# A change to a kernel

A Trainium2 kernel in Tile for eight cores. Each change is traced through the code before it is run; then its result is given, and at the end why.

## The inputs

From the reference program:

~~~python
D_MODEL = 2048
BATCH = 1
SEQ = 256
DEPTH = 2
HEAD_DIM = 128
ROT_DIM = HEAD_DIM // 4
ROPE_THETA = 500000.0
NORM_EPS = 1e-6
D_FF = 4 * D_MODEL
D_PLE = 256
N_A_LAYERS = DEPTH // 2
N_B_LAYERS = DEPTH - N_A_LAYERS
QBLOCK = 128
NEG_INF = -1e30
FORCE_SCORE = 1e9
TINY = 1e-20
DILATED_GROUPS = ((128, 1), (512, 4), (2048, 16))
HEADS_PER_GROUP_A = D_MODEL // (2 * HEAD_DIM)
NSA_HEADS = D_MODEL // HEAD_DIM
NSA_KV_GROUPS = 4
CMP_LEN = 32
CMP_STRIDE = 16
CMP_HIDDEN = 2 * HEAD_DIM
SLC_LEN = 64
SLC_TOP_N = 16
WIN_LEN = 512
N_NSA_BRANCH = 3
kernel_name = "yoco_dilated_nsa_hybrid"
_drawn_inputs = setup_float32
def setup_float32(seed: int = 0) -> dict:
    key = jax.random.key(0)
    ks = jax.random.split(key, 24)
    f32 = jnp.float32
    def nrm(k, shape, fan_in, scale=1.0):
        return jax.random.normal(k, shape, f32) * (scale * fan_in ** -0.5)
    def gain(k, shape):
        return 1.0 + 0.02 * jax.random.normal(k, shape, f32)
    GA = len(DILATED_GROUPS)
    a_in_cols = 3 * GA * HEADS_PER_GROUP_A * HEAD_DIM
    a_out_rows = HEADS_PER_GROUP_A * HEAD_DIM
    b_q_cols = NSA_HEADS * HEAD_DIM + N_NSA_BRANCH * NSA_HEADS
    kv_cols = 6 * NSA_KV_GROUPS * HEAD_DIM
    return {
        "x": jax.random.normal(ks[0], (BATCH, SEQ, D_MODEL), f32),
        "p": jax.random.normal(ks[1], (DEPTH, BATCH, SEQ, D_PLE), f32),
        "a_w_in": nrm(ks[2], (N_A_LAYERS, D_MODEL, a_in_cols), D_MODEL),
        "a_w_out": nrm(ks[3], (N_A_LAYERS, a_out_rows, D_MODEL), a_out_rows),
        "b_w_qg": nrm(ks[4], (N_B_LAYERS, D_MODEL, b_q_cols), D_MODEL),
        "b_w_out": nrm(ks[5], (N_B_LAYERS, NSA_HEADS * HEAD_DIM, D_MODEL), NSA_HEADS * HEAD_DIM),
        "kv_norm_g": gain(ks[6], (D_MODEL,)),
        "w_kv_shared": nrm(ks[7], (D_MODEL, kv_cols), D_MODEL),
        "cmp_pe_k": 0.1 * jax.random.normal(ks[8], (CMP_LEN, HEAD_DIM), f32),
        "cmp_w1_k": nrm(ks[9], (CMP_LEN * HEAD_DIM, CMP_HIDDEN), CMP_LEN * HEAD_DIM),
        "cmp_w2_k": nrm(ks[10], (CMP_HIDDEN, HEAD_DIM), CMP_HIDDEN, 2.0),
        "cmp_pe_v": 0.1 * jax.random.normal(ks[11], (CMP_LEN, HEAD_DIM), f32),
        "cmp_w1_v": nrm(ks[12], (CMP_LEN * HEAD_DIM, CMP_HIDDEN), CMP_LEN * HEAD_DIM),
        "cmp_w2_v": nrm(ks[13], (CMP_HIDDEN, HEAD_DIM), CMP_HIDDEN, 2.0),
        "attn_norm_g": gain(ks[14], (DEPTH, D_MODEL)),
        "mlp_norm_g": gain(ks[15], (DEPTH, D_MODEL)),
        "mlp_w1": nrm(ks[16], (DEPTH, D_MODEL, D_FF), D_MODEL),
        "mlp_w2": nrm(ks[17], (DEPTH, D_FF, D_MODEL), D_FF, 0.5),
        "ple_norm_g": gain(ks[18], (DEPTH, D_MODEL)),
        "ple_w_gate": nrm(ks[19], (DEPTH, D_MODEL, D_MODEL), D_MODEL),
        "ple_w_proj": nrm(ks[20], (DEPTH, D_PLE, D_MODEL), D_PLE, 0.5),
        "final_norm_g": gain(ks[21], (D_MODEL,)),
    }
def setup_float32(seed=0):
    import zlib
    import numpy as np
    out = dict(_drawn_inputs(seed))
    spreads = {}
    factors = {'kv_norm_g': 6.148,
     'cmp_pe_k': 4.098,
     'attn_norm_g': 6.448,
     'mlp_norm_g': 3.634,
     'ple_norm_g': 64.0,
     'final_norm_g': 7.596,
     'cmp_pe_v': 8.0}
    for name, (base, spread) in spreads.items():
        noise = np.random.default_rng([zlib.crc32(name.encode()), seed]).standard_normal(out[name].shape)
        drawn = base * np.exp(spread * noise) if base else spread * noise
        out[name] = __import__('jax').numpy.asarray(drawn.astype(out[name].dtype))
    for name, factor in factors.items():
        out[name] = (out[name] * factor).astype(out[name].dtype)
    return out
def setup_inputs():
    return {k: jnp.asarray(v).astype(jnp.bfloat16) for k, v in setup_float32(0).items()}
~~~

## The kernel

This version passes the check below. Parts that the changes do not touch are left out, as marked.

~~~python
import ml_dtypes
import numpy as np
import concourse.bass as bass
from concourse import mybir
C8 = ("core_a", "core_b", "hbm")
F32 = mybir.dt.float32
BF = mybir.dt.bfloat16
F16 = mybir.dt.float16
ACTF = mybir.ActivationFunctionType
OP = mybir.AluOpType
AX = mybir.AxisListType
ET = mybir.EngineType
NEG = -1e30
EPS = 1e-6
TINY = 1e-20
QS = 128.0 ** -0.5
GELU_C = float(np.sqrt(2.0 / np.pi))
def input_shard_spec():
    col = (None, None, C8)
    return {
        "a_w_out": col,
        "mlp_w1": col,
# ... lines 23 to 35 left out
def _rope_tab(pos):
    inv = (np.float32(500000.0) ** (-np.arange(16, dtype=np.float32) * np.float32(2.0 / 32))).astype(np.float32)
    ang = (pos.astype(np.float32)[:, None] * inv[None, :]).astype(np.float32)
    c, s = np.cos(ang), np.sin(ang)
    return np.concatenate([c, c], 1).astype(np.float32), np.concatenate([-s, s], 1).astype(np.float32)
# ... lines 41 to 54 left out
    def m(t, s, g):
        ok = t >= s
        if g == 0:
            ok = ok & (t - s <= 128)
        elif g == 1:
            ok = ok & ((t - s) % 4 == 0)
        elif g == 2:
            ok = ok & ((t - s) % 16 == 0)
        return np.where(ok, 0.0, NEG)
# ... lines 64 to 98 left out
LOOK = 0.3
OFF_TRI = 768
OFF_OK = 896
OFF_CMP = (898, 914)
A, B = 0, 1
EST = {
# ... lines 105 to 229 left out
    'A53': (1.06, 0.00),
    'B41': (0.37, 1.44),
    'A54': (1.17, 0.00),
    'B42': (0.00, 0.36),
    'A55': (1.36, 0.00),
    'B43': (0.12, 0.43),
    'A56': (1.06, 2.99),
    'B44': (0.53, 2.50),
    'A57': (1.06, 0.00),
    'B45': (1.49, 1.89),
    'A58': (1.06, 0.00),
    'A59': (1.06, 0.00),
    'A60': (1.06, 0.00),
    'B46': (1.16, 0.00),
    'B47': (1.06, 2.23),
    'A61': (1.06, 0.00),
    'A62': (1.06, 0.00),
    'A63': (1.06, 0.00),
    'A64': (1.06, 1.78),
    'B48': (1.06, 0.00),
    'B49': (0.24, 0.00),
    'B50': (1.16, 0.00),
    'B51': (1.06, 0.00),
    'A65': (0.53, 0.50),
    'B52': (1.06, 0.00),
    'A66': (0.53, 0.65),
    'B53': (1.06, 0.00),
    'A67': (0.61, 2.96),
    'B54': (1.06, 0.00),
    'B55': (1.36, 0.00),
    'A68': (1.19, 0.00),
    'A69': (1.06, 4.50),
    'B56': (1.17, 0.79),
    'B57': (1.06, 0.00),
    'B58': (1.06, 0.00),
    'B59': (1.06, 0.00),
    'A70': (0.00, 0.00),
    'A71': (0.00, 0.00),
    'B60': (1.06, 0.00),
    'B61': (1.06, 0.00),
    'B62': (1.06, 0.00),
    'B63': (1.06, 0.00),
    'B64': (1.06, 0.00),
    'B65': (0.53, 2.09),
    'B66': (0.53, 0.98),
    'B67': (0.61, 0.33),
    'B68': (1.14, 0.00),
    'B69': (1.06, 4.50),
    'B70': (0.00, 0.00),
    'B71': (0.00, 0.00),
}
class K:
    def __init__(self, tc, ins, outs, pool, psum):
        self.tc, self.nc, self.ins, self.outs = tc, tc.nc, ins, outs
        self.pool, self.psum = pool, psum
        self.loads = []
        self.n = 0
        self.stage = "head"
        self.tag = "H"
        self.done = {}
        self.fresh = []
        self.wps = None
    def nm(self, s):
        self.n += 1
        return f"{s}_{self.stage}x{self.tag}_{self.n}"
    def ps(self, shape, dt=F32):
        return self.psum.tile(shape, dt, tag="ps", name=self.nm("ps"), bufs=5)
    def ps2(self, shape, dt=F32):
        return self.psum.tile(shape, dt, tag="ps2", name=self.nm("ps2"), bufs=1)
    def sb(self, shape, dt, tag, bufs=1):
        return self.pool.tile(shape, dt, tag=tag, name=self.nm(tag), bufs=bufs)
    def const(self, shape, dt, name):
        return self.pool.tile(shape, dt, tag=name, name=name, bufs=1)
    def ld(self, out, in_, depth=None):
        d = self.nc.sync.dma_start(out=out, in_=in_)
        if depth is not None and len(self.loads) >= depth:
            self.tc.add_manual_dep(
                d.ins, self.loads[-depth].ins.name,
                mybir.DependencyInfo(mybir.DependencyClass.Sync, mybir.DependencyReason.DATA),
                reason="bound the loads in flight")
        self.loads.append(d)
        return d
    def bcast(self, out, in_, pat, a2a=False):
        cc = self.cc
        sem = cc.sems[self.semi]
        self.semi += 1
        kw = {"rearrange": pat} if a2a else {"repeat": pat}
        inc = cc.remote_dma_broadcast_einops(out, in_, remote_sem=sem, **kw)
        return lambda: cc.wait_inc(sem, inc, acquire=[out])
    def warm(self, gap, w=None):
        n = int((0.75 * gap - 0.2) / 0.3)
        w = self.ident if w is None else w
        if n < 1:
            return
        if self.wps is None:
            self.wps = self.psum.tile([128, 4, 128], F32, tag="warm", name="warm_0", bufs=1)
        for _ in range(n):
            self.nc.tensor.matmul(self.wps[:], w, w.unsqueeze(1).to_broadcast([128, 4, 128]), start=True, stop=True)
    def event(self, name, extra=0.0):
        self.fresh.append((name, extra))
def _interleave(k, actors):
    t = 0.0
    live = [dict(name=n, ready=r, rank=p, gen=g, need=(), cls=0, i=0) for n, r, p, g in actors]
    while live:
        cand = []
        for a in live:
            if all(e in k.done for e in a["need"]):
                cand.append((max([t, a["ready"]] + [k.done[e] for e in a["need"]]), a))
        first = min(c[0] for c in cand)
        start, a = min(((s, a) for s, a in cand if s <= first + 0.15), key=lambda c: (c[1]["cls"], c[1]["rank"]))
        end = start + EST.get(f"{a['name']}{a['i']}", (0.0, 0.0))[0]
        for s2, a2 in cand:
            if a2["cls"] < a["cls"] or (a2["cls"] == a["cls"] and a2["rank"] < a["rank"]):
                if s2 < end and s2 - start <= LOOK * (end - s2):
                    start, a = s2, a2
                    end = start + EST.get(f"{a['name']}{a['i']}", (0.0, 0.0))[0]
        k.warm(start - t)
        k.tag = f"{a['name']}{a['i']}"
        a["i"] += 1
        _i0 = k.nc.next_id()
        try:
            r = next(a["gen"])
        except StopIteration:
            live.remove(a)
            r = (0.0, 0.0)
        dur, lat = EST.get(k.tag, r[:2])
        print('LOG',k.tag,k.stage,round(start,2),dur,lat,_i0,k.nc.next_id())
        t = start + dur
        a["ready"] = t + lat
        a["need"] = r[2] if len(r) > 2 else ()
        a["cls"] = r[3] if len(r) > 3 else 0
        for name, extra in k.fresh:
            k.done[name] = t + extra
        k.fresh.clear()
def kernel(tc, ins, outs):
    with (
        tc.sbuf_pool(name="sb", bufs=1) as pool,
        tc.psum_pool(name="ps", bufs=1) as psum,
        tc.manual_schedule(engines={ET.PE, ET.Activation, ET.DVE, ET.SP}),
    ):
        _build(K(tc, ins, outs, pool, psum))
def _build(k):
    tc, nc, ins, outs = k.tc, k.nc, k.ins, k.outs
    mm, tr, act, dve, pl = nc.tensor.matmul, nc.tensor.transpose, nc.scalar, nc.vector, nc.gpsimd
    pid = nc.sync.partition_id()
    pidv = nc.vector.partition_id()
    cf_np, cr_np, cm_np, id_np, pcf_np, pch_np = _tables()
    cf_d, cr_d, cm_d, id_d = (nc.inline_tensor(t, n) for t, n in ((cf_np, "tab_cf"), (cr_np, "tab_cr"), (cm_np, "tab_cm"), (id_np, "tab_id")))
    pcf_d, pch_d = nc.inline_tensor(pcf_np, "tab_pcf"), nc.inline_tensor(pch_np, "tab_pch")
    RB = [[k.const([128, 2080], F16, f"rb{X}{i}") for i in range(3)] for X in range(2)]
    kvrecv = [k.const([128, 24, 128], F16, f"kvr{X}") for X in range(2)]
    strecv = [[k.const([8, 128], F32, f"st{X}{i}") for i in range(2)] for X in range(2)]
    cmprecv = [k.const([128, 8, 32], F32, f"cmpr{X}") for X in range(2)]
    shared = [t[:] for row in RB for t in row] + [t[:] for t in kvrecv + cmprecv] + [t[:] for row in strecv for t in row]
    ident_t = k.const([128, 128], BF, "ident")
    ident = k.ident = ident_t[:]
    gin = k.const([56, 128], BF, "gin")
    x = ins["x"][0]
    xb = [RB[1][1][:, 0:2048].bitcast(BF), RB[1][2][:, 0:2048].bitcast(BF)]
    k.ld(xb[0][:, 0:1024], x[0:128, 0:1024])
    k.ld(ident, id_d[:, :])
    k.ld(gin[0:16, :], ins["attn_norm_g"][0].rearrange("(k p) -> k p", p=128))
    k.ld(xb[0][:, 1024:2048], x[0:128, 1024:2048])
    k.ld(xb[1], x[128:256, :])
    cold = k.const([128, 128], BF, "cold")
    dve.memset(cold[:], 1.0)
    k.warm(3.5, cold[:])
    a_in = ins["a_w_in"][0].rearrange("(k p) c -> p k c", p=128)
    w_in = k.sb([128, 16, 1024], BF, "slotA")
    w_in8 = k.sb([128, 16, 128], BF, "slotD")
    cf = k.const([128, 128], F32, "cf")
    cr = k.const([8, 128], F32, "cr")
    cm = k.const([128, 930], BF, "cm")
    xo = k.sb([128, 2, 256], BF, "htok", 2)
    for kk in range(16):
        k.ld(w_in[:, kk, :], a_in[:, kk, bass.ds(pid * 1024, 1024)])
    k.ld(cf[:], cf_d[:, :])
    k.ld(cm[:], cm_d[:, :])
    for q in range(4):
        k.ld(w_in8[:, 4 * q:4 * q + 4, :], a_in[:, 4 * q:4 * q + 4, bass.ds(pid * 128 + 8192, 128)], 4)
    k.ld(xo[:], x[:, bass.ds(pid * 256, 256)].rearrange("(t p) c -> p t c", p=128), 4)
# ... lines 411 to 414 left out
    DEP = 3
# ... lines 416 to 425 left out
    dve.memset(nhalf[:], -0.5)
    def rstd_col(ss, tag):
        ms = k.sb([128, 1], F32, tag + "ms", 2)
        dve.tensor_scalar(ms[:], ss, 1.0 / 2048, EPS, OP.mult, OP.add)
        r = k.sb([128, 1], F32, tag, 2)
        pl.tensor_tensor(r[:], ms[:], nhalf[:], OP.pow)
        return r
# ... lines 433 to 436 left out
    def gcol(i, c):
        return gT[:, 48 + 2 * i + c:49 + 2 * i + c]
    def bc(ap, shape):
        return ap.to_broadcast(shape)
    xgTh = [k.sb([128, 8, 256], F16, f"part{i}") for i in range(2)]
    for X in range(2):
        for hf in range(2):
# ... lines 444 to 450 left out
            else:
                for j in range(8):
                    act.mul(xgTh[1][:, j, X * 128:(X + 1) * 128], pt[:, j, :], gT[:, 8 + j:9 + j])
    rq = []
    for X in range(2):
        ss = k.sb([128, 1], F32, "ss0", 2)
        junk = k.sb([128, 2048], BF, "slotG")
        act.activation(junk[:], xb[X], ACTF.Square, accum_out=ss[:])
        r = rstd_col(ss[:], f"rq{X}")
        rq.append((r,))
    acc = [[k.ps([128, 4, 128]) for s in range(2)] for X in range(2)]
    def xgl(kk, X):
        return xgTh[kk // 8][:, kk % 8, X * 128:(X + 1) * 128]
    def qkv_mm(kk, X):
        for s in range(2):
            mm(acc[X][s][:], xgl(kk, X), w_in[:, kk, 512 * s:512 * s + 512], start=(kk == 0), stop=(kk == 15))
# ... lines 467 to 476 left out
    W = {}
    def load_w1(L, halves=(0, 1)):
        if 0 in halves:
            W["w1", L] = k.sb([128, 16, 1024], BF, "slotB")
        w1 = W["w1", L]
        s1 = ins["mlp_w1"][L].rearrange("(k p) c -> p k c", p=128)
        for c in halves:
            for q in range(8):
                if L == 0:
                    k.ld(w1[:, 2 * q:2 * q + 2, c * 512:c * 512 + 512], s1[:, 2 * q:2 * q + 2, c * 512:c * 512 + 512], 4)
                else:
                    k.ld(w1[:, 2 * q + c, :], s1[:, 2 * q + c, :], 3)
    def load_w2(L):
        w2 = k.sb([128, 8, 2048], BF, "slotA")
        s2 = ins["mlp_w2"][L].rearrange("(k p) c -> p k c", p=128)
        for q, z in [(i % 8, i // 8) for i in range(16)]:
                k.ld(w2[:, q, z * 1024:(z + 1) * 1024], s2[:, q, z * 1024:(z + 1) * 1024], 4 if L == 0 else 3)
                if L == 0 and q == 7 and z == 0:
                    load_p()
        W["w2", L] = w2
    def load_256(src, key, slot="slotG"):
        w = k.sb([128, 16, 256], BF, slot)
        s = src.rearrange("(k p) c -> p k c", p=128)
        for q in range(4):
            k.ld(w[:, 4 * q:4 * q + 4, :], s[:, 4 * q:4 * q + 4, :], 3)
        W[key] = w
    def load_p():
        t = k.sb([128, 8, 256], BF, "part1")
        W["p"], W["wp"] = [], []
        for L in range(2):
            pi, wp = t[:, 4 * L:4 * L + 2, :], t[:, 4 * L + 2:4 * L + 4, :]
            k.ld(pi, ins["p"][L, 0].rearrange("(t p) c -> p t c", p=128), DEP)
            k.ld(wp, ins["ple_w_proj"][L].rearrange("(k p) c -> p k c", p=128), DEP)
            W["p"].append(pi)
            W["wp"].append(wp)
# ... lines 512 to 539 left out
    def when_both(key, fn):
        cnt[key] = cnt.get(key, 0) + 1
        if cnt[key] == 2:
            fn()
    load_w1(0)
    def rbk(kk):
        o = (kk % 2) * 1024 + (kk // 2) * 128
        return slice(o, o + 128)
    KORD = [2 * r for r in range(8)] + [2 * r + 1 for r in range(8)]
    with tc.collective(replica_groups=[list(range(8))], shared_outs=shared, sems=64) as cc:
        k.cc, k.semi = cc, 0
        H = [dict() for _ in range(2)]
# ... lines 552 to 563 left out
        def vpass():
            for kk in range(16):
                k.stage = "V"
                for X in range(2):
                    mm(vacc[X][:], xgl(kk, X), w_in8[:, kk, :], start=(kk == 0), stop=(kk == 15))
                if kk % 4 == 3:
                    yield (0.53, 0.3)
            for X in range(2):
                act.mul(vtok[X][:, 2, :], vacc[X][:], rq[X][0][:])
            load_w2(0)
            k.event("V", 0.6)
        def fillers():
            yield (0.0, 0.0, ("V", "o0A"))
            k.stage = "fill"
            pt = k.ps([128, 56], BF)
            tr(pt[:], gin[:, :], ident[0:56, 0:56])
            act.copy(gT[:, 16:56], pt[:, 16:56])
            for X in range(2):
                k.stage = "fill"
                pt = k.ps([128, 2, 128], BF)
                for c in range(2):
                    tr(pt[:, c, :], xo[:, X, c * 128:(c + 1) * 128], ident)
                dve.tensor_copy(hT[X][:], pt[:])
                for c in range(2):
                    next_g(X, c, 0)
                k.event("hT" + "AB"[X])
                yield (0.2, 0, ("p_ok",) if X else ("o0B",))
            for L in range(2):
                k.stage = "fill"
                pt = k.ps([128, 2, 256], BF)
                for t in range(2):
                    for c in range(2):
                        tr(pt[:, c, t * 128:(t + 1) * 128], W["p"][L][:, t, c * 128:(c + 1) * 128], ident)
                pTs = k.sb([128, 2, 256], BF, "htok", 2)
                dve.tensor_copy(pTs[:], pt[:])
                yield (0.3, 0.6)
                k.stage = "fill"
                pp = k.ps([128, 2, 256])
                for c in range(2):
                    for j in range(2):
                        mm(pp[:, c, :], pTs[:, j, c * 128:(c + 1) * 128], W["wp"][L][:, j, :], start=(j == 0), stop=(j == 1))
                act.mul(pptok[L][:], pp[:], 0.5)
                yield (0.5, 0.6)
            k.event("pp")
            yield (0.0, 0.0, ("l1loads",))
            for key, g0 in (("kv", 16), ("q", 32)):
                w = W[key]
                W[key + "g"] = w[:].bitcast(F16)
                for kk in range(16):
                    if key == "kv" or kk % 2:
                        dve.tensor_scalar(W[key + "g"][:, kk, :], w[:, kk, :], gT[:, g0 + kk:g0 + kk + 1], None, OP.mult)
                    else:
                        act.mul(W[key + "g"][:, kk, :], w[:, kk, :], gT[:, g0 + kk:g0 + kk + 1])
                    if kk == 15:
                        k.event("w" + key, 0.6)
                    if kk % 2:
                        yield (0.0, 0.5)
            yield (0.0, 0.0, ("mlp2_0",))
            k.stage = "fill"
            pt = k.ps([128, 8], BF)
            tr(pt[:], W["pe_in"][:], ident[0:8, 0:8])
            act.copy(peT[:], pt[:])
            k.event("peT")
        def rope(src, dst, cos, sin, shape, tag):
            ta = k.sb(shape, F32, tag + "a")
            tb = k.sb(shape, F32, tag + "b")
            dve.tensor_tensor(tb[:, :, 0:16], src[:, :, 16:32], sin[:, :, 0:16], OP.mult)
            dve.tensor_tensor(tb[:, :, 16:32], src[:, :, 0:16], sin[:, :, 16:32], OP.mult)
            dve.tensor_tensor(ta[:], src[:, :, 0:32], cos, OP.mult)
            dve.tensor_tensor(dst[:, :, 0:32], ta[:], tb[:], OP.add)
        def next_g(X, c, gi):
            act.mul(hTg[X][:, c, :], hT[X][:, c, :], gcol(gi, c))
        def add_send(X, c, ps, gi, dst, key, dt=F16):
            hg = k.sb([128, 128], dt, "hg", 6)
            if gi is None:
                dve.tensor_tensor(hg[:], ps, hT[X][:, c, :], OP.add)
            else:
                dve.scalar_tensor_tensor(hg[:], ps, gcol(gi, c), hTg[X][:, c, :], OP.mult, OP.add)
            H[X][key, c] = k.bcast(dst[:, c * 1024:(c + 1) * 1024].rearrange("p (r f) -> p r f", r=8),
                                   hg[:], "R p f -> S p R f")
            dve.tensor_tensor(hT[X][:, c, :], ps, hT[X][:, c, :], OP.add)
        def sq_c(X, c):
            sq = k.sb([128, 128], BF, f"sq{X}", 2)
            act.activation(sq[:], hT[X][:, c, :], ACTF.Square)
            H[X]["sq", c] = sq
        def stat_send(X, i):
            pst = k.ps([1, 128])
            for c in range(2):
                mm(pst[:], ones_bf[:], H[X]["sq", c][:], start=(c == 0), stop=(c == 1))
            st = k.sb([1, 128], F32, "strow", 2)
            act.copy(st[:], pst[:])
            H[X]["wait_st"] = k.bcast(strecv[X][i % 2][:], st[:], "R p f -> S (R p) f")
        def stat_inv(X, i):
            H[X]["wait_st"]()
            pst = k.ps([128, 128])
            mm(pst[:], ones8[:], strecv[X][i % 2][:], start=True, stop=True)
            r = k.sb([128, 128], F32, f"rbc{X}")
            dve.tensor_scalar(r[:], pst[:], 1.0 / 2048, EPS, OP.mult, OP.add)
            dve.reciprocal(r[:], r[:])
            H[X]["rbc"] = r
        def stat_col(X, i):
            H[X]["wait_st"]()
            pst = k.ps([128, 1])
            mm(pst[:], strecv[X][i % 2][:], ones8[:, 0:1], start=True, stop=True)
            H[X]["rc"] = rstd_col(pst[:], f"rc{X}")
        b16 = lambda t: t[:, 0:2048].bitcast(BF)
        f16 = lambda t: t[:, 0:2048]
        def outproj(X, w, nk, gi, dst, key):
            rb = RB[X][0]
            st = k.stage
            for c in range(2):
                k.stage = st
                po = k.ps([128, 128])
                for n, r in enumerate(range(8) if nk == 8 else KORD):
                    if c == 0 and n in (0, 8):
                        H[X]["o", n // 8]()
                    sl = slice(r * 128, r * 128 + 128) if nk == 8 else rbk(r)
                    mm(po[:], w[:, r, c * 128:(c + 1) * 128], rb[:, sl], start=(n == 0), stop=(n == nk - 1))
                add_send(X, c, po[:], gi, dst, key)
                sq_c(X, c)
                if c == 0 and nk == 16:
                    yield (1.06, 0.0)
            for c in range(2):
                next_g(X, c, gi + 1)
        def mlp(X, L, st_i):
            rb, dst = RB[X][1], f16(RB[X][2])
            w1 = W["w1", L]
            u = k.sb([128, 8, 128], BF, f"u{X}")
            pz = None
            for f in range(8):
                k.stage = f"m1{'AB'[X]}{L}"
                if f % 2 == 0:
                    pz = k.ps([128, 2, 128])
                for n, kk in enumerate(KORD):
                    if f == 0 and n in (0, 8):
                        H[X]["h", n // 8]()
                    mm(pz[:, f % 2, :], w1[:, kk, f * 128:(f + 1) * 128], rb[:, rbk(kk)], start=(n == 0), stop=(n == 15))
                if f % 2 == 1:
                    rl = k.sb([128, 2, 128], F16, f"rl{X}", 2)
                    act.activation(rl[:], pz[:], ACTF.Relu)
                    dve.tensor_tensor(u[:, f - 1:f + 1, :], rl[:], rl[:], OP.mult)
                if f == 0:
                    yield (1.06, 0.0, (), 1)
                    k.stage = f"st{'AB'[X]}{L}"
                    stat_send(X, st_i)
                if f == 6:
                    stat_inv(X, st_i)
                if f == 7:
                    when_both(("m1", L), lambda: load_w1(1, (0,)) if L == 0 else None)
                    k.event(f"mlp1_{L}")
                yield (1.06, 0.0 if f < 7 else 0.3, ("pp",) if f == 7 and X else (), 1)
            w2 = W["w2", L]
            part = k.sb([128, 2, 8, 128], F16, f"part{X}")
            py = None
            for j in range(16):
                k.stage = f"m2{'AB'[X]}{L}"
                c, sdst = j // 4 % 2, j // 8 * 4 + j % 4
                if j % 2 == 0:
                    py = k.ps([128, 2, 128])
                co = (2 * sdst + c) * 128
                for f in range(8):
                    mm(py[:, j % 2, :], w2[:, f, co:co + 128], u[:, f, :], start=(f == 0), stop=(f == 7))
                if j % 2 == 1:
                    dve.tensor_tensor(part[:, c, sdst - 1:sdst + 1, :], py[:],
                                      bc(H[X]["rbc"][:].unsqueeze(1), [128, 2, 128]), OP.mult)
                    if sdst == 7:
                        H[X]["a2a", c] = k.bcast(dst[:, c * 1024:(c + 1) * 1024].rearrange("p (r f) -> p r f", r=8),
                                                 part[:, c], "R p S f -> S p R f", a2a=True)
                    if j == 3 and X == 0 and L == 0:
                        k.event("p_ok")
                    if j == 15:
                        k.event(f"mlp2_{L}")
                    yield (1.06, 0.0 if j < 15 else 3.4, (), 1 if j < 15 else 0)
        def mlpsum(X, gi):
            rb = RB[X][2]
            st = k.stage
            for c in range(2):
                k.stage = st
                py = k.ps([128, 128])
                H[X]["a2a", c]()
                for r in range(8):
                    o = c * 1024 + r * 128
                    mm(py[:], id16[:], rb[:, o:o + 128], start=(r == 0), stop=(r == 7))
                add_send(X, c, py[:], gi, b16(RB[X][0]), "h", BF)
                sq_c(X, c)
                if c == 0:
                    yield (0.53, 0.5)
        def chain(X):
            nx = "AB"[X]
            yield (0.0, 0.0, ("r0A",) if X else ())
            k.stage = "a0" + nx
            snd = kvrecv[X][:].rearrange("p a b -> p (a b)")[:, 0:2048].bitcast(F32).rearrange("p (s f) -> p s f", s=8)
            act.mul(snd[:, 0:4, :], acc[X][0][:], rq[X][0][:])
            dve.tensor_scalar(snd[:, 4:8, :], acc[X][1][:], rq[X][0][:], None, OP.mult)
            rcv = RB[X][2][:, 0:2048].bitcast(F32).rearrange("p (s f) -> p s f", s=8)
            H[X]["qkv"] = k.bcast(rcv, snd, "R p S f -> S p R f", a2a=True)
            yield (0.0, 3.0 if X else 0.0, ("k0A",) if X else ())
            k.stage = "a0" + nx
            k.event("r0" + nx)
            H[X]["qkv"]()
            cs_ = bc(cf[:, X * 64:X * 64 + 32].unsqueeze(1), [128, 6, 32])
            sn_ = bc(cf[:, X * 64 + 32:X * 64 + 64].unsqueeze(1), [128, 6, 32])
            qk = rcv
            rope(qk[:, 0:6, :], qk[:, 0:6, :], cs_, sn_, [128, 6, 32], "rp")
            act.copy(vtok[X][:, 0:2, :], rcv[:, 6:8, :])
            yield (0.0, 1.4, ("sc0A",) if X else ())
            k.stage = "a0" + nx
            qT = k.sb([128, 3, 128], F32, "qT", 2)
            pq, pk = k.ps([128, 3, 128]), k.ps([128, 3, 128])
            for g in range(3):
                tr(pq[:, g, :], qk[:, g, :], id32)
            act.mul(qT[:], pq[:], QS)
            for g in range(3):
                tr(pk[:, g, :], qk[:, 3 + g, :], id32)
            dve.tensor_copy(kT[:, :, X * 128:(X + 1) * 128], pk[:])
            k.event("k0" + nx)
            yield (0.8, 0.6, ("hTA",) if X else ())
            k.stage = "a0" + nx
            nk = 128 * (X + 1)
            k.event("sc0" + nx)
            sc = k.ps2([128, 3, nk])
            for g in range(3):
                fst = g == 0 or (X == 1 and g == 2)
                if X == 1:
                    mm(sc[:, g, 0:128], ident, cm[:, 384 + g * 128:512 + g * 128], start=fst, stop=False)
                mm(sc[:, g, nk - 128:nk], ident, cm[:, g * 128:g * 128 + 128], start=fst and X == 0, stop=False)
            for g in range(3):
                mm(sc[:, g, :], qT[:, g, :], kT[:, g, 0:nk], start=False, stop=g == 2 or (X == 1 and g == 1))
            nm = k.sb([128, 1], F32, "nm0", 2)
            dve.tensor_reduce(nm[:], sc[:], AX.XY, OP.max, negate=True)
            den = k.sb([128, 1], F32, "den0", 2)
            P = k.sb([128, 4 * nk], F16, "P" + nx)
            act.activation(P[:, 0:3 * nk], sc[:].rearrange("p a b -> p (a b)"), ACTF.Exp, bias=nm[:], accum_out=den[:])
            yield (1.0 * (X + 1), 1.2 + 0.6 * X)
            k.stage = "a0" + nx
            rec = k.sb([128, 1], F32, "rec0", 2)
            dve.reciprocal(rec[:], den[:])
            dve.tensor_scalar(P[:, 0:3 * nk], P[:, 0:3 * nk], rec[:], None, OP.mult)
            yield (0.0, 0.5)
            k.stage = "a0" + nx
            nb = 3 * (X + 1)
            PT = k.sb([128, 4 * (X + 1), 128], F16, f"u{X}")
# ... lines 806 to 817 left out
            act.copy(o[:], po[:])
            H[X]["o", 0] = k.bcast(RB[X][0][:, 0:1024].rearrange("p (r f) -> p r f", r=8), o[:], "R p f -> S p R f")
            k.event("o0" + nx)
            yield (0.066 * nb, 3.4, ("hT" + nx,))
            k.stage = "op" + nx
            yield from outproj(X, w_o0, 8, 0, f16(RB[X][1]), "h")
            def after_o0():
                load_256(ins["ple_w_gate"][0], ("gate", 0))
                load_l1()
                k.event("l1loads", 25.0)
            when_both("o0", after_o0)
            yield (1.06, 3.0, (), 1)
# ... lines 830 to 840 left out
            for c in range(2):
                k.stage = "g0" + nx
                pg = k.ps([128, 128])
                for n, kk in enumerate(KORD):
                    if c == 0 and n in (0, 8):
                        H[X]["h", n // 8]()
                    mm(pg[:], rb[:, rbk(kk)], wg[:, kk, c * 128:(c + 1) * 128], start=(n == 0), stop=(n == 15))
                    if c == 0 and n == 11:
                        stat_col(X, 1)
                        rh = k.sb([128, 1], F32, "rh", 2)
                        dve.tensor_scalar(rh[:], H[X]["rc"][:], 0.5, None, OP.mult)
                t = k.sb([128, 128], F32, "zg", 2)
                act.activation(t[:], pg[:], ACTF.Tanh, scale=rh[:])
                dve.scalar_tensor_tensor(gup[:, c, :], t[:], 1.0, pptok[0][:, X, c * 128:c * 128 + 128], OP.add, OP.mult)
                yield (1.06, 0.0 if c == 0 else 0.7)
            for c in range(2):
# ... lines 857 to 863 left out
            def after_g0():
                load_256(ins["b_w_out"][0], "o1")
                load_w1(1, (1,))
                load_w2(1)
# ... lines 868 to 888 left out
            dve.tensor_scalar(kvr[:], pk[:, :, 0:32], rc[:], None, OP.mult)
            act.mul(kv16[:, :, 32:128], pk[:, :, 32:128], rc[:])
            rope(kvr, kv16, pcf[:, X, 0], pcf[:, X, 1], [128, 3, 32], "rp")
            H[X]["kv"] = k.bcast(kvrecv[X][:].rearrange("p (r b) c -> p r (b c)", r=8),
                                 kv16[:].rearrange("p b c -> p (b c)"), "R p f -> S p R f")
            k.event("kv_t" + nx, 5.2)
            yield (1.7, 0.0, ("wq",))
            k.stage = "q" + nx
# ... lines 897 to 908 left out
            dve.tensor_scalar(qr[:], pqv[:, :, 0:32], rcs[:, 0:1], None, OP.mult)
            act.mul(q16[:, :, 32:128], pqv[:, :, 32:128], rcs[:, 0:1])
            gt = k.sb([128, 48], F32, "gt", 2)
            act.activation(gt[:], pq[:, 256:304], ACTF.Tanh, scale=rcs[:, 1:2])
            cos = bc(cf[:, X * 64:X * 64 + 32].unsqueeze(1), [128, 2, 32])
            sin = bc(cf[:, X * 64 + 32:X * 64 + 64].unsqueeze(1), [128, 2, 32])
            rope(qr, q16, cos, sin, [128, 2, 32], "rq")
            gs = k.sb([128, 3, 2], F32, "gs" + nx)
            dve.tensor_scalar(gs[:], gt[:].rearrange("p (b h) -> p b h", b=3)[:, :, bass.ds(pidv * 2, 2)], 0.5, 0.5, OP.mult, OP.add)
            yield (1.3, 1.3)
            k.stage = "q" + nx
# ... lines 920 to 936 left out
            for v in range(2):
                pe_b = peT[:, 4 * v:4 * v + 4].unsqueeze(1).unsqueeze(3).to_broadcast([128, 4, 4, 8])
                dve.tensor_tensor(z[:, v], pz[:, 4 * v:4 * v + 4, :].rearrange("p g (l i) -> p g l i", l=4), pe_b, OP.add)
            ks_ = k.sb([128, 4, 128], F16, "qk", 2)
            src = kvrecv[X][:].rearrange("p (j g) c -> p j g c", g=4)
# ... lines 942 to 953 left out
            act.copy(cs[:, :, 1].rearrange("p g m i -> p m g i"), ph[:])
            H[X]["cmp"] = k.bcast(cmprecv[X][:], cs[:].rearrange("p g d m i -> p (g d) (m i)"), "R p S f -> S p R f", a2a=True)
            pt = k.ps([128, 2, 128], F16)
            for b in range(2):
                tr(pt[:, b, :], ks_[:, 2 * b, :], id16[:])
            act.copy(kT1[:, :, X * 128:(X + 1) * 128], pt[:])
            k.event("k1" + nx)
            yield (0.7, 0.4, ("k1A", "k1" + nx))
            k.stage = "s1" + nx
# ... lines 963 to 971 left out
            P = k.sb([128, 4, nk], F16, "P" + nx)
            gsv = gs[:, 1:3, :].rearrange("p b h -> p h b")
            for h in range(2):
                hs_ = slice(2 * h, 2 * h + 2)
                dve.tensor_reduce(nm[:, hs_], sc[:, hs_, :], AX.X, OP.max, negate=True)
                for i in (2 * h, 2 * h + 1):
                    act.activation(P[:, i, :], sc[:, i, :], ACTF.Exp, bias=nm[:, i:i + 1], accum_out=den[:, i:i + 1])
            H[X]["cmp"]()
            hs = k.sb([128, 32], F32, "hs", 2)
            dve.tensor_reduce(hs[:], cmprecv[X][:].rearrange("p r f -> p f r"), AX.X, OP.add)
            t1 = k.sb([128, 32], F32, "gl", 2)
            dve.tensor_tensor(t1[:], hs[:], hs[:], OP.mult)
            dve.tensor_scalar(t1[:], t1[:], 0.044715, 1.0, OP.mult, OP.add)
            dve.tensor_tensor(t1[:], t1[:], hs[:], OP.mult)
            act.activation(t1[:], t1[:], ACTF.Tanh, scale=GELU_C)
            ge = k.sb([128, 2, 2, 8], F16, "ge", 2)
            dve.scalar_tensor_tensor(ge[:].rearrange("p v h i -> p (v h i)"), t1[:], 1.0, hs[:], OP.add, OP.mult)
            yield (0.53 * (X + 1), 2.0 + 0.6 * X)
            k.stage = "c2" + nx
# ... lines 991 to 993 left out
                    mm(pc[:, v, :], ge[:, v, hh, :], W["wc2"][:, v, hh, :], start=(hh == 0), stop=(hh == 1))
            kcr = k.sb([8, 1, 32], F32, "kcr", 2)
            kc16 = k.sb([8, 1, 128], F16, "kc16", 2)
            dve.tensor_scalar(kcr[:, 0, :], pc[:, 0, 0:32], 0.5, None, OP.mult)
            act.mul(kc16[:, 0, 32:128], pc[:, 0, 32:128], 0.5)
            act.mul(vc[X][:], pc[:, 1, :], 0.5)
            cos = cr[:, X * 64:X * 64 + 32].unsqueeze(1)
            sin = cr[:, X * 64 + 32:X * 64 + 64].unsqueeze(1)
            rope(kcr, kc16, cos, sin, [8, 1, 32], "rc8")
            for h in range(2):
                hs_ = slice(2 * h, 2 * h + 2)
                dve.reciprocal(fac[:, hs_], den[:, hs_])
                dve.tensor_tensor(fac[:, hs_], fac[:, hs_], gsv[:, h, :], OP.mult)
                for i in (2 * h, 2 * h + 1):
                    dve.tensor_scalar(P[:, i, :], P[:, i, :], fac[:, i:i + 1], None, OP.mult)
            yield (0.2, 0.9)
            k.stage = "c2" + nx
            pt = k.ps([128, 8], F16)
            tr(pt[:], kc16[:, 0, :], id16[0:8, 0:8])
            act.copy(kcT[:, 8 * X:8 * X + 8], pt[:])
            k.event("kc" + nx)
            yield (0.03, 0.4, ("kcA", "kc" + nx))
            k.stage = "c2" + nx
            nb = X + 1
            n = 8 * nb
            sc = k.ps([128, 2, n])
            for h in range(2):
                mm(sc[:, h, :], ident, cm[:, OFF_CMP[X]:OFF_CMP[X] + n], start=True, stop=False)
                mm(sc[:, h, :], qT[:, h, :], kcT[:, 0:n], start=False, stop=True)
            nm = k.sb([128, 2], F32, "nmc", 2)
            dve.tensor_reduce(nm[:], sc[:], AX.X, OP.max, negate=True)
            den = k.sb([128, 2], F32, "denc", 2)
            Pc = k.sb([128, 2, 16], F16, "Pc", 2)
            for h in range(2):
                act.activation(Pc[:, h, 0:n], sc[:, h, :], ACTF.Exp, bias=nm[:, h:h + 1], accum_out=den[:, h:h + 1])
            fac = k.sb([128, 2], F32, "facc", 2)
            dve.tensor_scalar(fac[:], den[:], TINY, None, OP.max)
            dve.reciprocal(fac[:], fac[:])
            dve.tensor_tensor(fac[:], fac[:], gs[:, 0, :], OP.mult)
            if X == 0:
                dve.tensor_tensor(fac[:], fac[:], bc(cm[:, OFF_OK:OFF_OK + 1], [128, 2]), OP.mult)
            for h in range(2):
                dve.tensor_scalar(Pc[:, h, 0:n], Pc[:, h, 0:n], fac[:, h:h + 1], None, OP.mult)
            yield (0.1, 0.3)
            k.stage = "s1" + nx
            PT = k.sb([128, 4 * nb, 128], F16, f"u{X}")
            for q in range(2):
                pp = k.ps([128, 2 * nb, 128], F16)
                for i in (2 * q, 2 * q + 1):
                    for t in range(nb):
                        tr(pp[:, (i - 2 * q) * nb + t, :], P[:, i, t * 128:(t + 1) * 128], id16[:])
                (act.copy if q == 0 else dve.tensor_copy)(PT[:, 2 * q * nb:2 * (q + 1) * nb, :], pp[:])
            yield (0.27 * nb, 0.8)
            k.stage = "c2" + nx
            pp = k.ps([8, 2, 2, 128], F16)
            for h in range(2):
                for r in range(nb):
                    tr(pp[:, h, r, :], Pc[:, h, 8 * r:8 * r + 8], id16[:])
            PTc = k.sb([8, 2, 2, 128], F16, "PTc")
            act.copy(PTc[:, :, 0:nb, :], pp[:, :, 0:nb, :])
            dsto = RB[X][0][:, 0:2048]
            for h in range(2):
                po = k.ps([128, 128])
                todo = [(ksel[t][:, 1 + 2 * b, :], PT[:, (2 * h + b) * nb + t, :]) for b in range(2) for t in range(nb)]
                todo += [(vc[r][:], PTc[:, h, r, :]) for r in range(nb)]
                for i, (l, r_) in enumerate(todo):
                    mm(po[:], l, r_, start=(i == 0), stop=(i == len(todo) - 1))
                o = k.sb([128, 128], F16, "o1", 2)
                if h == 0:
                    act.copy(o[:], po[:])
                else:
                    dve.tensor_copy(o[:], po[:])
                H[X]["o", h] = k.bcast(dsto[:, h * 1024:(h + 1) * 1024].rearrange("p (r f) -> p r f", r=8),
                                       o[:], "R p f -> S p R f")
            k.event("att1" + nx)
            yield (1.2, 3.3)
            k.stage = "op" + nx
            yield from outproj(X, W["o1"], 16, 2, f16(RB[X][1]), "h")
            yield (1.06, 3.0, (), 1)
            yield from mlp(X, 1, 3)
            k.stage = "ms" + nx
            yield from mlpsum(X, 3)
            yield (0.53, 0.8)
            k.stage = "ms" + nx
            stat_send(X, 4)
            pt = k.ps([128, 2, 128])
            for c in range(2):
                tr(pt[:, c, :], hT[X][:, c, :], id32)
            ht = k.sb([128, 256], F32, "htok", 2)
            act.copy(ht[:], pt[:].rearrange("p a b -> p (a b)"))
            yield (0.6, 1.7)
            wg = W["gate", 1]
            rb = b16(RB[X][0])
            fin = k.sb([128, 2, 130], F16, "fin", 2)
            dve.memset(fin[:, :, 129:130], 0.0)
            finr = RB[X][1][:, 0:2080]
            for c in range(2):
                k.stage = "g1" + nx
                pg = k.ps([128, 128])
                for n, kk in enumerate(KORD):
                    if c == 0 and n in (0, 8):
                        H[X]["h", n // 8]()
                    mm(pg[:], rb[:, rbk(kk)], wg[:, kk, c * 128:(c + 1) * 128], start=(n == 0), stop=(n == 15))
                    if c == 0 and n == 11:
                        stat_col(X, 4)
                        rh = k.sb([128, 1], F32, "rh", 2)
                        dve.tensor_scalar(rh[:], H[X]["rc"][:], 0.5, None, OP.mult)
                cs_ = slice(c * 128, c * 128 + 128)
                t = k.sb([128, 128], F32, "zg", 2)
                act.activation(t[:], pg[:], ACTF.Tanh, scale=rh[:])
                dve.scalar_tensor_tensor(t[:], t[:], 1.0, pptok[1][:, X, cs_], OP.add, OP.mult)
                dve.tensor_tensor(ht[:, cs_], ht[:, cs_], t[:], OP.add)
                junk = k.sb([128, 128], F32, "zg", 2)
                ssf = k.sb([128, 1], F32, "ssf", 2)
                act.activation(junk[:], ht[:, cs_], ACTF.Square, accum_out=ssf[:])
                dve.tensor_tensor(fin[:, c, 0:128], ht[:, cs_], W["gf"][:, cs_], OP.mult)
                dve.tensor_copy(fin[:, c, 128:129].bitcast(BF), ssf[:])
                H[X]["fin", c] = k.bcast(finr[:, c * 1040:(c + 1) * 1040].rearrange("p (r f) -> p r f", r=8),
                                         fin[:, c, :], "R p f -> S p R f")
                yield (1.06, 0.0 if c == 0 else 4.5)
            k.stage = "fin" + nx
            for c in range(2):
                H[X]["fin", c]()
            fr = finr.rearrange("p (c r f) -> p c r f", c=2, r=8)
            ss = k.sb([128, 1], F32, "ssr", 2)
            dve.tensor_reduce(ss[:], finr.rearrange("p (q f) -> p q f", q=16)[:, :, 128:129].bitcast(BF), AX.XY, OP.add)
            r = rstd_col(ss[:], f"rc{X}")
            ob = k.sb([128, 8, 2, 128], BF, f"part{X}")
            for q in range(2):
                sl = slice(4 * q, 4 * q + 4)
                for c in range(2):
                    if q == 0 and c == 0:
                        act.mul(ob[:, 4:8, 1, :], fr[:, 1, 4:8, 0:128], r[:])
                    if q == 0 or c == 0:
                        dve.tensor_scalar(ob[:, sl, c, :], fr[:, c, sl, 0:128], r[:], None, OP.mult)
                (nc.sync if q == 0 else nc.scalar).dma_start(
                    out=outs[0][0, X * 128:(X + 1) * 128, q * 1024:(q + 1) * 1024],
                    in_=ob[:, sl].rearrange("p r c f -> p (r c f)"))
            yield (0.0, 0.0)
        _interleave(k, [("A", 0.0, 0, chain(A)), ("B", 0.3, 1, chain(B)), ("V", 1.5, 2, vpass()), ("F", 9.0, 3, fillers())])
~~~

## The check

Each version is built for the chip and then run in the instruction-level simulator with its race detector on. The run must end, and the outputs must be finite and agree with the reference within bounds. A version can fail by a data race, a semaphore race, a deadlock, NaN or inf, wrong values, a read of memory that it has not written, or a refusal by the build. The simulator fills memory that was never written with NaN and refuses most reads of bytes that still belong to an earlier tile. Tile gives a tile its slot at its first write; tiles of one tag take their slots in the order in which the code first writes them, while other ready work may be reordered; a deadlock over slots is found when the kernel is built. The race detector takes semaphore waits and drains, with what follows from them, as order. Queue order serves between TensorE's matmuls and transposes, except in the row-tile case below; on another engine it does not order a compute instruction's write after an earlier compute instruction's read, whatever the distance. It also counts as data races, when nothing orders them, two engines on one PSUM bank and 32-partition quadrant, reads included; two matmuls from different row tiles of one tiling mode into one bank and quadrant; and two Pool instructions in which different Q7 cores both read or both write the same 16 partitions, the cores being counted from each operand's start partition. A wait on an engine's compute instruction covers its earlier compute instructions. Most reads of SBUF or PSUM bytes last written under another tensor's name are refused, padding included.

## Change 1, to the kernel above

~~~diff
--- before.py
+++ after.py
@@ -317,7 +317,7 @@
         inc = cc.remote_dma_broadcast_einops(out, in_, remote_sem=sem, **kw)
         return lambda: cc.wait_inc(sem, inc, acquire=[out])
     def warm(self, gap, w=None):
-        n = int((0.75 * gap - 0.2) / 0.3)
+        n = int((0.65 * gap - 0.2) / 0.3)
         w = self.ident if w is None else w
         if n < 1:
             return
@@ -711,6 +711,7 @@
                 if f == 7:
                     when_both(("m1", L), lambda: load_w1(1, (0,)) if L == 0 else None)
                     k.event(f"mlp1_{L}")
+                    k.event(f"m1done{L}{'AB'[X]}")
                 yield (1.06, 0.0 if f < 7 else 0.3, ("pp",) if f == 7 and X else (), 1)
             w2 = W["w2", L]
             part = k.sb([128, 2, 8, 128], F16, f"part{X}")
@@ -1081,11 +1082,10 @@
                 tr(pt[:, c, :], hT[X][:, c, :], id32)
             ht = k.sb([128, 256], F32, "htok", 2)
             act.copy(ht[:], pt[:].rearrange("p a b -> p (a b)"))
-            yield (0.6, 1.7)
+            yield (0.6, 1.7, () if X else ("m1done1B",))
             wg = W["gate", 1]
             rb = b16(RB[X][0])
             fin = k.sb([128, 2, 130], F16, "fin", 2)
-            dve.memset(fin[:, :, 129:130], 0.0)
             finr = RB[X][1][:, 0:2080]
             for c in range(2):
                 k.stage = "g1" + nx
@@ -1104,30 +1104,29 @@
                 dve.scalar_tensor_tensor(t[:], t[:], 1.0, pptok[1][:, X, cs_], OP.add, OP.mult)
                 dve.tensor_tensor(ht[:, cs_], ht[:, cs_], t[:], OP.add)
                 junk = k.sb([128, 128], F32, "zg", 2)
-                ssf = k.sb([128, 1], F32, "ssf", 2)
-                act.activation(junk[:], ht[:, cs_], ACTF.Square, accum_out=ssf[:])
+                act.activation(junk[:], ht[:, cs_], ACTF.Square, accum_out=fin[:, c, 128:130].bitcast(F32))
                 dve.tensor_tensor(fin[:, c, 0:128], ht[:, cs_], W["gf"][:, cs_], OP.mult)
-                dve.tensor_copy(fin[:, c, 128:129].bitcast(BF), ssf[:])
-                H[X]["fin", c] = k.bcast(finr[:, c * 1040:(c + 1) * 1040].rearrange("p (r f) -> p r f", r=8),
-                                         fin[:, c, :], "R p f -> S p R f")
+                H[X]["fin", c] = k.bcast(finr[:, c * 1040:(c + 1) * 1040].bitcast(F32).rearrange("p (r f) -> p r f", r=8),
+                                         fin[:, c, :].bitcast(F32), "R p f -> S p R f")
                 yield (1.06, 0.0 if c == 0 else 4.5)
             k.stage = "fin" + nx
             for c in range(2):
                 H[X]["fin", c]()
             fr = finr.rearrange("p (c r f) -> p c r f", c=2, r=8)
             ss = k.sb([128, 1], F32, "ssr", 2)
-            dve.tensor_reduce(ss[:], finr.rearrange("p (q f) -> p q f", q=16)[:, :, 128:129].bitcast(BF), AX.XY, OP.add)
+            dve.tensor_reduce(ss[:], finr.rearrange("p (q f) -> p q f", q=16)[:, :, 128:130].bitcast(F32), AX.XY, OP.add)
             r = rstd_col(ss[:], f"rc{X}")
             ob = k.sb([128, 8, 2, 128], BF, f"part{X}")
-            for q in range(2):
-                sl = slice(4 * q, 4 * q + 4)
-                for c in range(2):
-                    if q == 0 and c == 0:
-                        act.mul(ob[:, 4:8, 1, :], fr[:, 1, 4:8, 0:128], r[:])
-                    if q == 0 or c == 0:
-                        dve.tensor_scalar(ob[:, sl, c, :], fr[:, c, sl, 0:128], r[:], None, OP.mult)
-                (nc.sync if q == 0 else nc.scalar).dma_start(
-                    out=outs[0][0, X * 128:(X + 1) * 128, q * 1024:(q + 1) * 1024],
-                    in_=ob[:, sl].rearrange("p r c f -> p (r c f)"))
+            for q in range(4):
+                sl = slice(2 * q, 2 * q + 2)
+                dve.tensor_scalar(ob[:, sl, 0, :], fr[:, 0, sl, 0:128], r[:], None, OP.mult)
+                if q == 3:
+                    dve.tensor_scalar(ob[:, sl, 1, :], fr[:, 1, sl, 0:128], r[:], None, OP.mult)
+                else:
+                    act.mul(ob[:, sl, 1, :], fr[:, 1, sl, 0:128], r[:])
+                if q % 2:
+                    (nc.sync if q == 1 else nc.scalar).dma_start(
+                        out=outs[0][0, X * 128:(X + 1) * 128, (q // 2) * 1024:(q // 2 + 1) * 1024],
+                        in_=ob[:, 2 * q - 2:2 * q + 2].rearrange("p r c f -> p (r c f)"))
             yield (0.0, 0.0)
         _interleave(k, [("A", 0.0, 0, chain(A)), ("B", 0.3, 1, chain(B)), ("V", 1.5, 2, vpass()), ("F", 9.0, 3, fillers())])
~~~

### Trace

1. The diff, in order.
 - `warm`: factor 0.75 becomes 0.65, so fewer dummy matmuls go into the `warm` PSUM tile.
 - `mlp`, f == 7: a new event `m1done{L}{A|B}`.
 - The yield before g1: chain A now needs `m1done1B`. The memset of `fin` column 129 goes.
 - g1: the Square's accumulator goes into `fin[:, c, 128:130]` seen as fp32. Tag `ssf` and its copy go. The broadcast moves fp32 views of `fin` and `RB[X][1]`.
 - fin: the reduce reads columns 128:130 as fp32. The output scaling becomes four quarters split over DVE and ACT, with two stores.

2. `warm`. The first call is `k.warm(3.5, cold[:])`: (0.65·3.5 − 0.2)/0.3 = 6.9, so 6 matmuls instead of 8. A zero gap gives −0.67, `int` makes it 0, and `n < 1` returns. `wps` is allocated only after that test and is written by the first matmul that follows. No printed line reads it. Each matmul has `start=True, stop=True` and fills 4·128 fp32 = 2048 bytes, one bank. Fewer of them removes no ordering that a consumer relies on.

3. The new event. Could `_interleave` run out of candidates? A's last step before g1 sets need = `("m1done1B",)`. B fires it in its own f == 7 step of `mlp(X, 1, 3)`: L = 1 and X = 1 give the name `m1done1B`, which matches. The name goes to `k.fresh`, and `k.done` gets it when that step returns. What B needs up to there is `k1A`, `kcA`, `hTA`, `wq` and similar, plus `pp` after f == 7. A passed its own k1 and kc steps long before its g1, and `pp` comes from the fillers, which wait on `l1loads` only afterwards. No event emitted in A's g1 or fin steps is needed by B in the printed lines. So B stays a candidate until the event fires, `min` never sees an empty list through this need, and A resumes. The step count per actor is unchanged, so the `EST` keys keep their meaning.

4. Does the later g1 of A close a wait cycle on chip or over slots? PE order on every core becomes: A's transposes and `stat_send(A, 4)`, B's m1 up to f = 7, then A's g1. B's m1 waits on B's `h` broadcasts and B's statistics, neither of which depends on A's g1. All cores run the same program, so the semaphore index `semi` advances in the same order everywhere, still with one per broadcast. Slots: A's `ht` (tag `htok`, 2 buffers) lives longer. The later user of that tag is B's `ht`, which takes the other slot, the older `pTs` tiles having been consumed early. A's PSUM tile `pt` is freed by `act.copy(ht...)`, issued before B's steps and independent of them. `zg` takes two tiles per c, and each pair is consumed on ACT and DVE in the same step. No ring forms.

5. `fin` bytes. The tile is [128, 2, 130] fp16, so a c-row is 260 bytes. The accumulator's address is 256 for c = 0 and 260 + 256 = 516 for c = 1, both multiples of 4, as the Trainium skill's SBUF page on operand start alignment requires for fp32. Its shape is [128, 1] fp32. ScalarE may write SBUF, and the `junk` output is fp32 as well.

6. With the memset gone, is any byte unwritten before the broadcast reads it? For each c, `dve.tensor_tensor(fin[:, c, 0:128], ...)` writes bytes 0–255 and the accumulator writes bytes 256–259 of the 260. That is complete. The broadcast of c = 0 reads only row 0, so row 1 may still be unwritten. Its source now has writers on two engines, ACT and DVE. Both are recorded on the same tile before the broadcast is issued, and Tile orders the send after both. Does the accumulator need a zero start? The same form with a fresh destination is used for `ss` and `den`, which are then consumed as plain sums with no clearing, so the result is stored rather than added to old contents.

7. Receive side. `finr[:, c*1040:(c+1)*1040]` is 2080 bytes, or 520 fp32, and `r=8` gives f = 65. The source is 130 fp16 = 65 fp32. Shapes and dtypes agree, and c = 1 starts at byte 2080, a multiple of 4. Both ends are fp32, so no cast occurs. Received row q begins at 260·q, and its sum is at 260·q + 256, which is what `[:, :, 128:130]` with q = 16 selects. The fp32 view is [128, 16, 1] with a step of 65 elements. Summing 16 values over XY gives the total over 8 ranks × 2 halves, as `1.0 / 2048` in `rstd_col` expects. The fp32 path also drops a bf16 rounding. The fp16 reads `fr[..., 0:128]` never touch the sum's two halves.

8. Can a peer's `fin` write land while this core still reads `RB[X][1]` in m1? The send depends on g1's tanh, scaled by `rh`, which comes from `stat_col(X, 4)`, which waits for every core's statistics row. Each core produces that row after its m1 and m2 on PE. The Square that now produces the sum reads `ht` after the gate add, so the new writer hangs from the same chain. For both c, `H[X]["fin", c]()` precedes the reduce and acquires the whole 520-element destination, including the sum.

9. Output loop. q = 0: rows 0–1, c = 0 on DVE, c = 1 on ACT. q = 1: rows 2–3 likewise, then the sync store of `ob[:, 0:4]` to columns 0–1023. q = 2: rows 4–5, DVE and ACT. q = 3: rows 6–7, both on DVE, then the scalar store of `ob[:, 4:8]` to columns 1024–2047. Every (r, c) pair is written once, and element r·256 + c·128 + f is the original layout. Writers are disjoint in bytes. Each store has its RAW dependencies on DVE and ACT; the ACT-issued one waits for DVE's q = 3, and DVE needs nothing later from ACT there. `r` as a [128, 1] fp32 operand is legal on both engines, and everything is in SBUF.

10. Left-out lines (`load_l1` and where `gate` 1 is loaded) do not decide: A's g1 only moves later. The riskiest new access is the accumulator write into `fin[:, c, 128:130].bitcast(F32)` followed by the fp32 reduce of the received rows. The 4-byte offsets and the 65-element rows close it, together with the wait `H[X]["fin", c]()`. What remains is the builder taking a size-changing bitcast of a stepped view, where the step (130 fp16) divides evenly. The forecast is a pass.

Verdict before the run: it passes the check (chance of passing: 87 in 100).

### Result

The version passed the check.

## Why change 1 passed

A near version produced NaN or inf:

~~~text
concourse.bass_interp.WorkerFailure: Worker process crashed during simulation: 1 (exit code 1), 2 (exit code 1), 3 (exit code 1), 4 (exit code 1), 5 (exit code 1), 6 (exit code 1), 7 (exit code 1), 8 (exit code 1)
Worker 1 raised bass_rust.NonfiniteError: fin_m1B1xA68_342_2988 has 4 nan elements, 0.02403846153846154%
(The other workers' errors are in this exception's `raised`, and on stderr.)
~~~

From that version to this one:

~~~diff
--- before.py
+++ after.py
@@ -1107,6 +1107,6 @@
                 act.activation(junk[:], ht[:, cs_], ACTF.Square, accum_out=fin[:, c, 128:130].bitcast(F32))
                 dve.tensor_tensor(fin[:, c, 0:128], ht[:, cs_], W["gf"][:, cs_], OP.mult)
-                H[X]["fin", c] = k.bcast(finr[:, c * 1040:(c + 1) * 1040].rearrange("p (r f) -> p r f", r=8),
-                                         fin[:, c, :], "R p f -> S p R f")
+                H[X]["fin", c] = k.bcast(finr[:, c * 1040:(c + 1) * 1040].bitcast(F32).rearrange("p (r f) -> p r f", r=8),
+                                         fin[:, c, :].bitcast(F32), "R p f -> S p R f")
                 yield (1.06, 0.0 if c == 0 else 4.5)
             k.stage = "fin" + nx
~~~

The most fragile place is the send of the row sum. `accum_out=fin[:, c, 128:130].bitcast(F32)` puts an fp32 bit pattern into two columns of an fp16 tile, and the bytes must cross the broadcast unread as fp16. The fp32 views on both ends of `k.bcast` do that: 130 fp16 become 65 fp32, the 65th being the sum, finite.

The near version differs only in those two arguments, sending `fin[:, c, :]` as fp16. The message counts 4 NaN elements at 0.02403846%, so 16640 elements: 128 × 130, one c row. The likely source is column 128, the low 16 bits of each sum: five all-ones bits are an fp16 infinity or NaN, about 1 pattern in 32, so about 4 of 128 partitions. Column 129, the high half, would need a sum near 2^121. The other 128 columns hold ordinary products.

The deciding rule is read from the message's element count and from the repair: the simulator tests an operand's elements in the dtype it is read as. In the starting kernel `fin[:, c, 128:129].bitcast(BF)` carried the sum rounded to bf16, and column 129 was zero, so nothing read as NaN. The readers stay consistent: `fr` takes columns 0:128, the reduce takes 128:130 as fp32. Whether a plain byte copy on a chip would mind the fp16 view is not run.

The trace in hindsight. Step 7 carried the pass: it matched 65 fp32 on both ends and placed each sum at byte 260·q + 256, where the reduce reads it. It took the fp32 view as a question of shape and cast, and did not see that the view also keeps the sum's low half from being read as fp16, the fault of the near version. So the risk was covered by the right line but for a partial reason. The result settles step 10's doubt about the size-changing `bitcast` of a stepped view. Steps 3 and 4 rest partly on left-out lines, among them `load_l1`, the load of `gate` 1 and parts of `chain`, for the claim that no wait cycle forms.

To carry over. When a change packs an fp32 value into columns of a 16-bit tile, check the dtype in which every later operand, a broadcast included, reads those bytes: in this simulator the low half read as fp16 can count as NaN.
